# A change to a kernel

A Trainium2 kernel in raw Bass for eight cores. Each change is traced through the code before it is run; then its result is given, and at the end why.

## The inputs

From the reference program:

~~~python
D_MODEL = 1024
BATCH = 1
SEQ = 1024
DEPTH = 1
M_HEADS = 4
M_HEAD_DIM = 128
M_WIDTH = M_HEADS * M_HEAD_DIM
M_CONV = 4
M_CHUNK = 64
A_HEADS = 8
A_NOPE = 64
A_ROPE = 32
A_V = 64
A_QK = A_NOPE + A_ROPE
A_Q_RANK = 256
A_KV_RANK = 128
A_WIDTH = A_HEADS * A_V
ROPE_THETA = 10000.0
Q_BLOCK = 128
D_FF = ((8 * D_MODEL + 3 * 256 - 1) // (3 * 256)) * 256
NORM_EPS = 1e-6
IN_SIZES = (M_WIDTH, M_WIDTH, M_WIDTH, M_WIDTH, M_HEADS, M_HEADS,
            A_Q_RANK, A_KV_RANK, A_ROPE, D_MODEL, D_MODEL)
D_IN = sum(IN_SIZES)
kernel_name = "hybrid_mlstm_mla_gated_block"
_drawn_inputs = setup_inputs
def setup_inputs(seed: int = 0) -> dict:
    key = jax.random.key(seed)
    ks = jax.random.split(key, 24)
    f32 = jnp.float32
    nrm = lambda k, shape, s: jax.random.normal(k, shape, f32) * s
    gain = lambda k, shape: 1.0 + 0.02 * jax.random.normal(k, shape, f32)
    L = DEPTH
    x = jax.random.normal(ks[0], (BATCH, SEQ, D_MODEL), f32)
    c = jax.random.normal(ks[1], (BATCH, D_MODEL), f32)
    offs = jax.random.randint(ks[2], (BATCH, 1), 0, 1024, dtype=jnp.int32)
    positions = (offs + jnp.arange(SEQ, dtype=jnp.int32)[None, :]).astype(jnp.int32)
    return {
        "x": x,
        "c": c,
        "positions": positions,
        "w_ada": nrm(ks[3], (L, D_MODEL, 6 * D_MODEL), 0.5 * D_MODEL ** -0.5),
        "b_ada": nrm(ks[4], (L, 6 * D_MODEL), 0.02),
        "g_mix": gain(ks[5], (L, D_MODEL)),
        "w_in": nrm(ks[6], (L, D_MODEL, D_IN), D_MODEL ** -0.5),
        "conv_w": nrm(ks[7], (L, M_CONV, 2 * M_WIDTH), M_CONV ** -0.5),
        "conv_b": nrm(ks[8], (L, 2 * M_WIDTH), 0.02),
        "b_igate": nrm(ks[9], (L, M_HEADS), 0.1),
        "b_fgate": jnp.linspace(3.0, 6.0, M_HEADS, dtype=f32)[None, :] + nrm(ks[10], (L, M_HEADS), 0.1),
        "g_mhead": gain(ks[11], (L, M_WIDTH)),
        "g_q_lat": gain(ks[12], (L, A_Q_RANK)),
        "w_uq": nrm(ks[13], (L, A_Q_RANK, A_HEADS * A_QK), A_Q_RANK ** -0.5),
        "g_kv_lat": gain(ks[14], (L, A_KV_RANK)),
        "w_ukv": nrm(ks[15], (L, A_KV_RANK, A_HEADS * (A_NOPE + A_V)), A_KV_RANK ** -0.5),
        "w_branch_m": nrm(ks[16], (L, M_WIDTH, D_MODEL), M_WIDTH ** -0.5),
        "w_branch_a": nrm(ks[17], (L, A_WIDTH, D_MODEL), A_WIDTH ** -0.5),
        "w_out": nrm(ks[18], (L, D_MODEL, D_MODEL), D_MODEL ** -0.5),
        "g_ffn": gain(ks[19], (L, D_MODEL)),
        "w_ffn_in": nrm(ks[20], (L, D_MODEL, 2 * D_FF), D_MODEL ** -0.5),
        "w_ffn_out": nrm(ks[21], (L, D_FF, D_MODEL), D_FF ** -0.5),
        "g_final": gain(ks[22], (D_MODEL,)),
    }
def setup_inputs(seed=0):
    import zlib
    import numpy as np
    out = dict(_drawn_inputs(seed))
    spreads = {}
    factors = {'b_ada': 3.092,
     'g_mix': 8.0,
     'conv_b': 193.711,
     'b_igate': 64.0,
     'g_mhead': 30.894,
     'g_q_lat': 8.0,
     'w_uq': 3.002,
     'g_kv_lat': 8.0,
     'g_ffn': 8.0,
     'g_final': 23.348}
    for name, (base, spread) in spreads.items():
        noise = np.random.default_rng([zlib.crc32(name.encode()), seed]).standard_normal(out[name].shape)
        drawn = base * np.exp(spread * noise) if base else spread * noise
        out[name] = __import__('jax').numpy.asarray(drawn.astype(out[name].dtype))
    for name, factor in factors.items():
        out[name] = (out[name] * factor).astype(out[name].dtype)
    return out
~~~

## The kernel

This version passes the check below. Parts that the changes do not touch are left out, as marked.

~~~python
from contextlib import ExitStack
import numpy as np
import concourse.bass as bass
from concourse import mybir
F32, F32R, I32 = mybir.dt.float32, mybir.dt.float32r, mybir.dt.int32
ALU, ACT, AX = mybir.AluOpType, mybir.ActivationFunctionType, mybir.AxisListType
P = 128
BANK = 512
CORES = 8
S = 1024
D = 1024
NC = S // P
OWN = NC - 1
KT = D // P
MH, MD = 4, 128
MW = MH * MD
CONV = 4
VA = MD + 2
AH, NOPE, ROPE, AV = 8, 64, 32, 64
AQK = NOPE + ROPE
QR, KVR = 256, 128
AW = AH * AV
FF = ((8 * D + 3 * 256 - 1) // (3 * 256)) * 256
FT = FF // P
EPS = 1e-6
NEG = -1e30
HALO = P + CONV
C_K, C_V, C_O, C_I, C_F = MW, 2 * MW, 3 * MW, 4 * MW, 4 * MW + MH
C_QL = C_F + MH
C_KVL = C_QL + QR
C_KR = C_KVL + KVR
C_GATE = C_KR + ROPE
LKR, LF, LI, LW = KVR, KVR + ROPE, KVR + ROPE + MH, KVR + ROPE + 2 * MH
PW = 1024
P_KM, P_LV, P_V, P_QM, P_QL, P_OM, P_G, P_BM, P_BA, P_OUT, P_FI = 0, 4, 7, 11, 15, 17, 21, 37, 41, 45, 53
FB = FF // 256
P_FO = P_FI + 4 * FB
NPANEL = P_FO + FT
LVW, LVK, VW = LW + MD, 3, (MH - 1) * MD
RAW, XP, XRAW, SLOTS = 4, 4, 8, 4
NADA = 6 * KT
def run(first, n):
    return tuple(range(first, first + n))
def ada(first, n):
    return run(NPANEL + first, n)
LOAD_X = (*ada(0, 2), P_KM, *ada(2, 2))
LOAD_KEYS = (*ada(4, 2), P_KM + 1, *ada(6, 4), P_KM + 2, *ada(10, 2), P_KM + 3, *ada(12, 4))
XPIECES = KT // 2
PIECES = ((0, 0, 1), (1, 0, 1), (0, 1, 2), (1, 1, 2), *((k, 0, 2) for k in range(2, KT)))
POOL_LOW = tuple(n for n, (k, _, _) in enumerate(PIECES) if k in (3, 5, 7))
POOL_PANELS = run(P_KM + 1, 3)
LOAD_VALUES = (*run(P_LV, 3), *ada(16, 2), P_V, *run(P_QM, 4), *run(P_QL, 2), *ada(18, 4), P_V + 1, P_V + 2, *ada(22, 3), P_V + 3, *ada(25, 3),
               *run(P_OM, 4), *run(P_G, 4))
LOAD_GATES = (*run(P_G + 4, 4), *ada(28, 2), *run(P_G + 8, 4), *ada(30, 2))
LOAD_LAST_GATES = (*run(P_G + 12, 4), *ada(32, 2), *run(P_BM, 2))
LOAD_BRANCH = (*ada(34, 2), P_BM + 2, *ada(36, 2), P_BM + 3, *ada(38, 6), *run(P_BA, 4))
LOAD_TAIL = (*ada(44, 4), *run(P_OUT, NPANEL - P_OUT))
LOADS = ((run(0, RAW + XP), LOAD_X + LOAD_KEYS + LOAD_VALUES + LOAD_GATES), (run(0, RAW), LOAD_LAST_GATES),
         (run(0, RAW) + run(RAW + XP, XRAW), LOAD_BRANCH + LOAD_TAIL))
def places():
    where, last, turns, position = {}, {}, {}, 0
    for slots, loads in LOADS:
        for n in loads:
            slot = min(slots, key=lambda i: last[i][0] if i in last else -1)
            where[n] = (slot, turns.get(slot, 0), last[slot][1] if slot in last else None)
            last[slot] = (position, n)
            turns[slot] = turns.get(slot, 0) + 1
            position += 1
    return where
COLS = {}
# ... lines 71 to 73 left out
NCOLS = sum(n for _, n in COLS.values())
R_MH, R_BG = 0, MW
NROWS = R_BG + 2 * MH
K_ID, K_TMASK, K_TRIS, K_TRII, K_INV = 0, P, 2 * P, 3 * P, 4 * P
K_GMASK = K_INV + ROPE // 2
K_VALID, K_QVALID = K_GMASK + NC, K_GMASK + 2 * NC
NCONST = K_QVALID + HALO
VORDER = (3, 4, 5, 6, 7, 0, 1, 2)
WHERE = places()
SCALE = AQK ** -0.5
HALVES = (slice(0, BANK), slice(BANK, D))
TURN = (6.28125, 1.93500518798828125e-3, 3.0192172958656e-7)
MAGIC = 1.5 * 2.0 ** 23
# ... lines 87 to 104 left out
    def __init__(self, eng, sem, n=0):
        self.eng, self.sem, self.n = eng, sem, n
    def then(self, ins):
        ins.then_inc(self.sem, 1)
        self.n += 1
        return ins
    def wait(self):
        self.eng.wait_ge(self.sem, self.n)
def col(m, name, n=0):
    return m.cols[:, COLS[name][0] + n:COLS[name][0] + n + 1]
def kn(ap, k):
    return ap.rearrange("p (k n) -> p k n", k=k)
def bc(ap, n):
    return ap.unsqueeze(2).broadcast_to([ap.shape[0], ap.shape[1], n])
def width(n):
    return LVK * LVW if P_LV <= n < P_V else 2 * VW if P_V <= n < P_QM else PW
def raw(m, n):
    slot, w = WHERE[n][0], width(n)
    return m.raw[:, slot, 0:w] if slot < RAW else m.xp[:, slot - RAW, 0:w] if slot < RAW + XP else m.xraw[:, slot - RAW - XP, 0:w]
def landed(eng, m, n):
    slot, turn, _ = WHERE[n]
    earlier = 1 if RAW + XP <= slot < RAW + XP + 2 * XPIECES else 0
    eng.wait_ge(m.raw_landed[slot], 16 * (turn + earlier + 1))
def whole(n):
    return P_QM <= n < P_BM
def nth(n):
    return n if n < P_QM else n - (P_BM - P_QM)
def load(sp, m, n):
    slot, _, last = WHERE[n]
    if last is not None:
        if whole(last):
            sp.wait_ge(m.raw_used, last - P_QM + 1)
        elif last >= NPANEL:
            sp.wait_ge(m.ada_done, last - NPANEL + 1)
        else:
            sp.wait_ge(m.w_lo, nth(last) + 1)
    src = m.io.w_ada[n - NPANEL] if n >= NPANEL else m.io.panels[n, :, 0:width(n)]
    sp.dma_start(raw(m, n), src).then_inc(m.raw_landed[slot], 16)
def ada_dot(dve, m, i):
    w = raw(m, NPANEL + i)
    landed(dve, m, NPANEL + i)
    dve.scalar_tensor_tensor(out=w, in0=w, scalar=1.0, in1=m.csil[:, :], op0=ALU.mult, op1=ALU.mult,
                             accum_out=m.ada[:, i:i + 1]).then_inc(m.ada_done, 1)
def split_hi(act, m, n):
    landed(act, m, n)
    if nth(n) >= SLOTS:
        act.wait_ge(m.w_used, nth(n) - SLOTS + 1)
    act.activation(m.whi[:, nth(n) % SLOTS, 0:width(n)], raw(m, n), ACT.Copy).then_inc(m.w_hi, 1)
def split_lo(dve, m, n):
    dve.wait_ge(m.w_hi, nth(n) + 1)
    if nth(n) >= SLOTS:
        dve.wait_ge(m.w_used, nth(n) - SLOTS + 1)
    dve.tensor_tensor(m.wlo[:, nth(n) % SLOTS, 0:width(n)], raw(m, n), m.whi[:, nth(n) % SLOTS, 0:width(n)],
                      ALU.subtract).then_inc(m.w_lo, 1)
def panel(m, n, k):
    return kn(m.whi[:, nth(n) % SLOTS, 0:width(n)], k), kn(m.wlo[:, nth(n) % SLOTS, 0:width(n)], k)
def panel_ready(pe, m, n):
    pe.wait_ge(m.w_lo, nth(n) + 1)
def product(pe, out, lhs, rhs, start, stop):
    pe.matmul(out, lhs[0], rhs[0], start=start, stop=False)
    pe.matmul(out, lhs[0], rhs[1], start=False, stop=False)
    return pe.matmul(out, lhs[1], rhs[0], start=False, stop=stop)
def banks(m, n, w=BANK):
    return m.ps[:, n * BANK:n * BANK + w]
def whole_columns(pe, m, x, bank, n, k0, kn_, n0, start, stop):
    landed(pe, m, n)
    w = kn(raw(m, n), kn_)
    for k in range(kn_):
        mm = pe.matmul(banks(m, bank, n0), x[:, k0 + k, :], w[:, k, :], start=start and k == 0, stop=stop and k == kn_ - 1)
    mm.then_inc(m.raw_used, 1)
def stage_project(nc, m, io):
    with ExitStack() as ctx:
        alloc = lambda name, shape, dt=F32: ctx.enter_context(nc.sbuf_tensor(name, shape, dt))
        sem = lambda name: nc.alloc_semaphore(name)
# ... lines 179 to 189 left out
        sq = alloc("sq", [P, 2, QR])
        squares = temp.rearrange("p s (k n) -> p s k n", k=2)
        rot = m.gos[:, :].rearrange("p (a t n) -> p a t n", a=4, t=NC)
        u_late = m.u_late
# ... lines 194 to 198 left out
        c_landed = sem("c_landed")
        c_sig, c_sil, c_spread, c_ready = sem("c_sig"), sem("c_sil"), sem("c_spread"), sem("c_ready")
        sq_act, sq_dve, sq_used = (sem(n) for n in ("sq_act", "sq_dve", "sq_used"))
        ms_ready, rms_ready, rms_spread, rms_wide = (sem(n) for n in ("ms_ready", "rms_ready", "rms_spread", "rms_wide"))
        ready = sem("pool_ready")
        x_scaled, u_ready, u_wide, ulo_ready, ulo_pool = (sem(n) for n in ("x_scaled", "u_ready", "u_wide", "ulo_ready", "ulo_pool"))
# ... lines 205 to 212 left out
        def tokens(n):
            return slice(PIECES[n][1] * BANK, PIECES[n][2] * BANK)
        def low_ready(eng, n):
            mine = sum(i in POOL_LOW for i in range(n + 1))
            if n in POOL_LOW:
                eng.wait_ge(ulo_pool, mine)
            else:
                eng.wait_ge(ulo_ready, n + 1 - mine)
        def low_all_ready(eng):
            eng.wait_ge(ulo_ready, len(PIECES) - len(POOL_LOW))
            eng.wait_ge(ulo_pool, len(POOL_LOW))
        def on_sync(sp):
            sp.dma_start(csil[0:1, :], io.c).then_inc(c_landed, 16)
            def half_of_x(half):
                for j in range(XPIECES):
                    sp.dma_start(xs[:, 2 * j:2 * j + 2, half * BANK:(half + 1) * BANK], io.xt[half, j]).then_inc(x_landed[half * XPIECES + j], 16)
            half_of_x(0)
            sp.dma_start(m.ident, io.const[:, K_ID:K_ID + P]).then_inc(const_landed, 16)
            sp.dma_start(m.cols[:, :], io.cols).then_inc(cols_landed, 16)
            for n in LOAD_X:
                load(sp, m, n)
            half_of_x(1)
            for n in LOAD_KEYS:
                load(sp, m, n)
                if n == P_KM + 2:
                    sp.dma_start(m.const[:, P:NCONST], io.const[:, P:NCONST]).then_inc(const_landed, 16)
                    sp.dma_start(pos_i[:, :], io.positions).then_inc(pos_landed, 16)
            sp.dma_start(m.rows[:, :], io.rows.partition_broadcast(P)).then_inc(rows_landed, 16)
            for n in LOAD_VALUES:
                load(sp, m, n)
        def on_pool(pool):
            own = Count(pool, m.pool_own)
            pool.memset(m.ones[:, :], 1.0).then_inc(ready, 1)
            pool.memset(m.neghalf[:, :], -0.5).then_inc(ready, 1)
            for s in range(2):
                pool.memset(conv[:, s, 0:CONV], 0.0).then_inc(ready, 1)
            for half in range(2):
                pool.wait_ge(ms_ready, 4 * half + 4)
                pool.tensor_tensor(m.stat[:, NC + 4 * half:NC + 4 * half + 4], m.stat[:, 4 * half:4 * half + 4], m.neghalf[:, 0:4], ALU.pow).then_inc(rms_ready, 1)
            def u_low(n):
                k, c = PIECES[n][0], tokens(n)
                pool.wait_ge(u_wide, sum(i in POOL_LOW for i in range(n + 1)))
                pool.tensor_tensor(ulo[:, k, c], xs[:, k, c], uhi[:, k, c], ALU.subtract).then_inc(ulo_pool, 1)
            for n, i in enumerate(POOL_LOW):
                split_lo(pool, m, POOL_PANELS[n])
                u_low(i)
            pool.wait_ge(u_ready, len(PIECES))
            low_all_ready(pool)
            pool.memset(m.vaug[:, :, :, MD:VA], 1.0).then_inc(ready, 1)
            pool.tensor_tensor(u_late, uhi[:, :, S - HALO:S], ulo[:, :, S - HALO:S], ALU.add).then_inc(late_ready, 1)
            step = lambda ins: (own.then(ins), own.wait())
            inv = m.const[:, K_INV:K_INV + ROPE // 2].unsqueeze(1).broadcast_to([P, NC, ROPE // 2])
            part_of_turns = rot[:, 0:2, :, :].rearrange("p a t n -> p a (t n)")
            pool.wait_ge(pos_ready, 1)
            pool.wait_ge(const_landed, 32)
            for half in range(2):
                step(pool.tensor_tensor(kn(ang[:, half, :], NC), bc(pos[:, :], ROPE // 2), inv, ALU.mult))
# ... lines 270 to 277 left out
            pool.tensor_scalar(ang[:, :, :], ang[:, :, :], 3.1415925, -3.1415925, ALU.min, ALU.max).then_inc(ang_ready, 1)
            s = m.stat[:, 2 * NC:3 * NC]
            pool.wait_ge(lat_sq, NC)
            step(pool.tensor_scalar(s, s, 1.0 / KVR, EPS, ALU.mult, ALU.add))
            pool.tensor_tensor(m.stat[:, 3 * NC:4 * NC], s, m.neghalf[:, 0:NC], ALU.pow).then_inc(lat_rms, 1)
            s = m.stat[:, 4 * NC:4 * NC + 1]
            pool.wait_ge(ql_sq, 1)
            step(pool.tensor_scalar(s, s, 1.0 / QR, EPS, ALU.mult, ALU.add))
            pool.tensor_tensor(m.stat[:, 4 * NC + 1:4 * NC + 2], s, m.neghalf[:, 0:1], ALU.pow).then_inc(ql_rms, 1)
            m.pool_steps = own.n
        def on_act(act):
            own = Count(act, m.act_own)
            act.wait_ge(c_landed, 16)
            act.activation(crow, csil[0:1, :], ACT.Sigmoid).then_inc(c_sig, 1)
            def spread(half):
                act.wait_ge(rms_spread, half + 1)
                act.activation(rms[:, half * BANK:(half + 1) * BANK], banks(m, 1 + 2 * half), ACT.Copy).then_inc(rms_wide, 1)
            def high_part(n):
                k, c = PIECES[n][0], tokens(n)
                act.wait_ge(x_scaled, n + 1)
                act.activation(uhi[:, k, c], xs[:, k, c], ACT.Identity, bias=aff[:, KT + k:KT + k + 1]).then_inc(u_ready, 1)
                if n in POOL_LOW:
                    act.activation(xs[:, k, c], xs[:, k, c], ACT.Identity, bias=aff[:, KT + k:KT + k + 1]).then_inc(u_wide, 1)
            for i in range(2 * XPIECES):
                half, j = divmod(i, XPIECES)
                act.wait_ge(x_landed[i], 16)
                if i >= 2:
                    act.wait_ge(sq_used, i - 1)
                n = 1 if half == 0 else 2
                act.activation(squares[:, i % 2, 0:n, :], xs[:, 2 * j:2 * j + n, half * BANK:(half + 1) * BANK], ACT.Square).then_inc(sq_act, 1)
                if i == 1:
                    act.wait_ge(c_spread, 1)
                    for half, c in enumerate(HALVES):
                        act.activation(csil[:, c], banks(m, 4 + 2 * half), ACT.Copy).then_inc(c_ready, 1)
                if i == XPIECES - 1:
                    split_hi(act, m, P_KM)
                    spread(0)
                    high_part(0)
                    high_part(1)
            spread(1)
            for n in range(2, len(PIECES)):
                high_part(n)
                k = PIECES[n][0]
                if n >= 3 and k in (1, 3, 5):
                    split_hi(act, m, P_KM + (k + 1) // 2)
                if k == 6:
                    act.wait_ge(pos_landed, 16)
                    act.activation(pos[:, :], pos_i[:, :], ACT.Copy).then_inc(pos_ready, 1)
            def keys_in(t):
                act.wait_ge(*((km_done, t + 1) if t < 3 else (m.w_used, P_KM + 4)))
                if t >= 2:
                    act.wait_ge(conv_acc, t - 1)
                else:
                    act.wait_ge(ready, 4)
                    act.wait_ge(sq_used, 2 * XPIECES)
                act.activation(temp[:, t % 2, :], banks(m, 2 * t, S), ACT.Copy).then_inc(km_copied, 1)
            def conv_first(t):
                act.wait_ge(km_drained, t + 1)
                act.activation(m.kt[:, t, :], conv[:, t % 2, 1:1 + S], ACT.Identity, scale=col(m, "conv_w", MH + t), bias=col(m, "conv_b", MH + t)).then_inc(conv_tap, 1)
            def conv_silu(t):
                act.wait_ge(conv_acc, t + 1)
                act.activation(m.kt[:, t, :], m.kt[:, t, :], ACT.Silu).then_inc(m.kt_ready, 1)
            def latent(t):
                if t == 0:
                    act.wait_ge(ready, 5)
                act.wait_ge(*((lat_done, t + 1) if t < 7 else (m.w_used, P_V)))
                act.activation(m.lat[:, t, :], banks(m, t, LW), ACT.Copy).then_inc(lat_drained, 1)
                act.activation(m.vaug[:, t, 0, 0:MD], banks(m, t)[:, LW:LVW], ACT.Copy).then_inc(v0_drained, 1)
            def values(i):
                t = VORDER[i]
                act.wait_ge(*((v_done, i + 1) if i < 7 else (m.w_used, P_V + 4)))
                act.activation(m.vaug[:, t, 1:MH, 0:MD], kn(banks(m, t, VW), MH - 1), ACT.Copy).then_inc(m.v_drained, 1)
            def high(first, n):
                for p in range(first, first + n):
                    split_hi(act, m, p)
            high(P_LV, 3)
            keys_in(0)
# ... lines 355 to 370 left out
            for t in range(NC):
                if t >= 2:
                    act.wait_ge(lat_sq, t - 1)
                act.activation(sq[:, t % 2, 0:KVR], m.lat[:, t, 0:KVR], ACT.Square, accum_out=m.stat[:, 2 * NC + t:2 * NC + t + 1]).then_inc(lat_sq, 1)
            conv_silu(3)
            act.wait_ge(late_ready, 1)
# ... lines 377 to 380 left out
            act.wait_ge(lat_sq, NC)
            act.activation(sq[:, 0, :], m.qlat[:, :], ACT.Square, accum_out=m.stat[:, 4 * NC:4 * NC + 1]).then_inc(ql_sq, 1)
            act.wait_ge(g_ready, 1)
            own.then(act.activation(gt[:, :, :], gx[:, :, :], ACT.Abs))
# ... lines 385 to 390 left out
            for t in range(NC):
                act.activation(m.ckv[:, t, :], m.ckv[:, t, :], ACT.Copy, scale=m.stat[:, 3 * NC + t:3 * NC + t + 1]).then_inc(m.ckv_ready, 1)
            act.wait_ge(ang_ready, 1)
            act.activation(m.cs[:, :, :], ang[:, :, :], ACT.Sin).then_inc(sin_ready, 1)
            high(P_V + 2, 1)
            act.wait_ge(ql_rms, 1)
            act.activation(m.qlat[:, :], m.qlat[:, :], ACT.Copy, scale=m.stat[:, 4 * NC + 1:4 * NC + 2]).then_inc(m.qlat_ready, 1)
            high(P_V + 3, 1)
            act.wait_ge(conv_acc, 5)
# ... lines 400 to 402 left out
        def on_dve(dve):
            own = Count(dve, m.dve_own, m.dve_steps)
            def step(ins):
                own.then(ins)
                own.wait()
            dve.wait_ge(c_sig, 1)
            dve.tensor_tensor(crow, crow, csil[0:1, :], ALU.mult).then_inc(c_sil, 1)
            def dots(first, n):
                for i in range(first, first + n):
                    ada_dot(dve, m, i)
            def affine(k):
                dve.wait_ge(m.ada_done, 2 * k + 2)
                dve.tensor_tensor(aff[:, KT + k:KT + k + 1], m.ada[:, 2 * k:2 * k + 1], col(m, "b_sh1", k), ALU.add).then_inc(aff_ready, 1)
                dve.scalar_tensor_tensor(out=aff[:, k:k + 1], in0=m.ada[:, 2 * k + 1:2 * k + 2], scalar=col(m, "b_sc1", k), in1=col(m, "g_mix", k),
                                         op0=ALU.add, op1=ALU.mult).then_inc(aff_ready, 1)
            def scaled(n):
                k, c = PIECES[n][0], tokens(n)
                dve.wait_ge(rms_wide, PIECES[n][2])
                dve.wait_ge(aff_ready, 2 * k + 2)
                for j in range(PIECES[n][1], PIECES[n][2]):
                    dve.wait_ge(x_landed[j * XPIECES + k // 2], 16)
                dve.scalar_tensor_tensor(out=xs[:, k, c], in0=xs[:, k, c], scalar=aff[:, k:k + 1], in1=rms[:, c], op0=ALU.mult, op1=ALU.mult).then_inc(x_scaled, 1)
            def u_low(n):
                k, c = PIECES[n][0], tokens(n)
                dve.wait_ge(u_ready, n + 1)
                dve.scalar_tensor_tensor(out=ulo[:, k, c], in0=xs[:, k, c], scalar=aff[:, KT + k:KT + k + 1], in1=uhi[:, k, c],
                                         op0=ALU.add, op1=ALU.subtract).then_inc(ulo_ready, 1)
            def low(first, n):
                for p in range(first, first + n):
                    split_lo(dve, m, p)
            def mean_square(half):
                dve.wait_ge(sq_used, XPIECES * (half + 1))
                for t in range(4):
                    dve.tensor_scalar(m.stat[:, 4 * half + t:4 * half + t + 1], banks(m, 2 * t + 1)[:, half:half + 1], 1.0 / D, EPS, ALU.mult, ALU.add).then_inc(ms_ready, 1)
            for j in range(XPIECES):
                dve.wait_ge(x_landed[j], 16)
                if j >= 2:
                    dve.wait_ge(sq_used, j - 1)
                x = xs[:, 2 * j + 1, 0:BANK]
                dve.tensor_tensor(squares[:, j % 2, 1, :], x, x, ALU.mult).then_inc(sq_dve, 1)
            dve.wait_ge(cols_landed, 16)
            c = COLS["b_sc1"][0]
            dve.tensor_scalar(m.cols[:, c:c + 2 * KT], m.cols[:, c:c + 2 * KT], 1.0, None, ALU.add).then_inc(b_ready, 1)
            dve.wait_ge(c_ready, 2)
            dve.wait_ge(b_ready, 1)
            mean_square(0)
            dots(0, 2)
            affine(0)
            scaled(0)
            low(P_KM, 1)
            u_low(0)
            dots(2, 2)
            affine(1)
            scaled(1)
            u_low(1)
            mean_square(1)
            scaled(2)
            scaled(3)
            u_low(2)
            for n in range(4, len(PIECES)):
                k = PIECES[n][0]
                dots(2 * k, 2)
                affine(k)
                scaled(n)
                if n - 1 not in POOL_LOW:
                    u_low(n - 1)
            if len(PIECES) - 1 not in POOL_LOW:
                u_low(len(PIECES) - 1)
            def keys_in(t):
                dve.wait_ge(km_copied, t + 1)
                dve.wait_ge(const_landed, 32)
                last = kn(temp[:, t % 2, :], NC)[:, :, P - CONV + 1:P]
                dve.tensor_tensor(last, last, bc(m.const[:, K_VALID:K_VALID + NC], CONV - 1), ALU.mult).then_inc(km_drained, 1)
            def taps(t, out, src, width, first):
                for j in range(1, CONV):
                    w = col(m, "conv_w", j * 2 * MH + t)
                    ins = dve.scalar_tensor_tensor(out=out, in0=src[:, first + j:first + j + width], scalar=w, in1=out, op0=ALU.mult, op1=ALU.add)
                    if j < CONV - 1:
                        step(ins)
                return ins
            def keys_conv(t):
                dve.wait_ge(conv_tap, t + 1)
                dve.wait_ge(km_drained, t + 1)
                taps(MH + t, m.kt[:, t, :], conv[:, t % 2, :], S, 1).then_inc(conv_acc, 1)
            dve.wait_ge(ready, 4)
            dve.wait_ge(m.w_lo, P_LV)
            low(P_LV, 3)
            dots(16, 2)
            keys_in(0)
            keys_in(1)
# ... lines 493 to 498 left out
            keys_conv(3)
            dots(18, 2)
            dve.wait_ge(lat_drained, NC)
            dve.wait_ge(rows_landed, 16)
# ... lines 503 to 526 left out
            dve.sem_inc(m.lf_ready, 1)
            dots(20, 2)
            low(P_V + 1, 1)
            dve.wait_ge(sin_ready, 1)
# ... lines 531 to 537 left out
            dve.tensor_tensor(m.kr[:, :, ROPE // 2:ROPE], rot[:, 2, :, :], rot[:, 3, :, :], ALU.add).then_inc(m.kr_ready, 1)
            dots(22, 2)
            low(P_V + 2, 1)
            dots(24, 1)
            low(P_V + 3, 1)
            dots(25, 3)
            m.dve_steps = own.n
        def on_pe(pe):
            pe.wait_ge(ready, 4)
            pe.wait_ge(c_sil, 1)
            for half, c in enumerate(HALVES):
                mm = pe.matmul(banks(m, 4 + 2 * half), m.ones[0:1, :], crow[:, c], start=True, stop=True)
            mm.then_inc(c_spread, 1)
            def sum_squares(i):
                half, j = divmod(i, XPIECES)
                if i == 0:
                    pe.wait_ge(ready, 1)
                pe.wait_ge(sq_act, i + 1)
                if half == 0:
                    pe.wait_ge(sq_dve, j + 1)
                for k in range(2):
                    for t in range(4):
                        mm = pe.matmul(banks(m, 2 * t + 1)[:, half:half + 1], squares[:, i % 2, k, t * P:(t + 1) * P], m.ones[:, 0:1],
                                       start=j + k == 0, stop=j == XPIECES - 1 and k == 1)
                mm.then_inc(sq_used, 1)
            def spread(half):
                pe.wait_ge(const_landed, 16)
                pe.wait_ge(rms_ready, half + 1)
                for t in range(4):
                    mm = pe.matmul(banks(m, 1 + 2 * half)[:, t * P:(t + 1) * P], m.stat[:, NC + 4 * half + t:NC + 4 * half + t + 1].broadcast_to([P, P]), m.ident,
                                   start=True, stop=True)
                mm.then_inc(rms_spread, 1)
            u = lambda k, c0, w: (uhi[:, k, c0:c0 + w], ulo[:, k, c0:c0 + w])
            def keys(t, half, k):
                w = [x[:, k % 2, t * P:(t + 1) * P] for x in panel(m, P_KM + k // 2, 2)]
                return product(pe, banks(m, 2 * t + half), w, u(k, half * BANK, BANK), k == 0, k == KT - 1)
            for i in range(XPIECES):
                sum_squares(i)
            spread(0)
            for n, (k, first, last) in enumerate(PIECES):
                if n == 0:
                    panel_ready(pe, m, P_KM)
                    pe.wait_ge(c_ready, 2)
                elif k % 2 == 0 and k:
                    panel_ready(pe, m, P_KM + k // 2)
                if n == 1:
                    sum_squares(XPIECES)
                elif n == 2:
                    for i in range(XPIECES + 1, 2 * XPIECES):
                        sum_squares(i)
                    spread(1)
                    pe.wait_ge(rms_wide, 2)
                low_ready(pe, n)
                for t in range(4):
                    for half in range(first, last):
                        mm = keys(t, half, k)
                    if k == KT - 1 and t < 3:
                        mm.then_inc(km_done, 1)
                if k % 2 and last == 2:
                    mm.then_inc(m.w_used, 1)
            for g in range(2):
                for j in range(3):
                    if g == 0:
                        panel_ready(pe, m, P_LV + j)
                    w = panel(m, P_LV + j, LVK)
                    ks = range(LVK * j, min(LVK * (j + 1), KT))
                    for t in range(4 * g, 4 * g + 4):
                        if j == 0 and t % 2 == 0:
                            pe.wait_ge(km_drained, t // 2 + 1)
                        for k in ks:
                            mm = product(pe, banks(m, t, LVW), u(k, t * P, P), [x[:, k % LVK, :] for x in w], k == 0, k == KT - 1)
                        if j == 2 and t < NC - 1:
                            mm.then_inc(lat_done, 1)
                    if g:
                        mm.then_inc(m.w_used, 1)
            pe.wait_ge(late_ready, 1)
            for first in range(2):
                for j in range(4):
                    landed(pe, m, P_QM + j)
                    w = kn(raw(m, P_QM + j), 2)
                    for t in (first, first + 2):
                        if j == 0 and first == 0:
                            pe.wait_ge(v0_drained, t // 2 + 1)
                        for k in range(2):
                            mm = pe.matmul(banks(m, t // 2)[:, t % 2 * HALO:(t % 2 + 1) * HALO], w[:, k, t * P:(t + 1) * P], u_late[:, 2 * j + k, :],
                                           start=j + k == 0, stop=j == 3 and k == 1)
                    if first:
                        mm.then_inc(m.raw_used, 1)
# ... lines 626 to 640 left out
def stage_mix(nc, m, io):
    with ExitStack() as ctx:
        alloc = lambda name, shape, dt=F32: ctx.enter_context(nc.sbuf_tensor(name, shape, dt))
        sem = lambda name: nc.alloc_semaphore(name)
# ... lines 645 to 647 left out
        KH, KL, QL, ONE = 0, 2 * ROPE, ROPE, 3 * ROPE
# ... lines 649 to 679 left out
        def on_sync(sp):
            sp.wait_ge(m.w_used, P_QM)
            sp.dma_start(wuq[:, :, :], io.w_uq.rearrange("(k p) n -> p k n", p=P)).then_inc(w_landed, 16)
            sp.dma_start(wukt[:, :, :], io.w_ukt).then_inc(w_landed, 16)
            sp.dma_start(wuv[:, :, :], io.w_uv).then_inc(w_landed, 16)
            sp.dma_start(kmask, io.kmask).then_inc(w_landed, 16)
            for n in LOAD_GATES + LOAD_LAST_GATES:
                load(sp, m, n)
            sp.wait_ge(num_done, 1)
            for n in LOAD_BRANCH:
                load(sp, m, n)
        def on_pool(pool):
            pool.wait_ge(m.z_drained, 2)
            pool.wait_ge(m.rows_landed, 16)
            pool.tensor_tensor(m.gos[:, :], m.gos[:, :], m.rows[:, R_MH:R_MH + MW], ALU.mult).then_inc(gos_ready, 1)
            for t in range(NC):
                pool.wait_ge(st_ready, t + 1)
                pool.wait_ge(d_ready, t + 1)
                pool.tensor_tensor(st[:, t, :], st[:, t, :], dd[:, t % 4, :], ALU.mult).then_inc(sw_ready, 1)
            pool.wait_ge(var_ready, 1)
            pool.tensor_tensor(var[:, :], var[:, :], m.neghalf[:, 0:MH], ALU.pow).then_inc(rms_ready, 1)
        def on_act(act):
# ... lines 702 to 705 left out
            act.activation(eye[:, :], m.ident, ACT.Copy)
            act.activation(qr[ONE:ONE + 1, :, :], m.ones[ONE:ONE + 1, :].unsqueeze(1).broadcast_to([1, AH, P]), ACT.Copy).then_inc(mask_ready, 1)
            for half in range(2):
                act.wait_ge(ckvt_done, half + 1)
# ... lines 710 to 713 left out
            def scores_t(t):
                act.wait_ge(st_done, t + 1)
                act.activation(st[:, t, :], banks(m, 3), ACT.Copy, scale=MD ** -0.5).then_inc(st_ready, 1)
            def gate(i):
                act.wait_ge(m.raw_used, P_G + 4 * i + 4 - P_QM)
                act.activation(m.gsig[:, i * BANK:(i + 1) * BANK], banks(m, 1), ACT.Copy).then_inc(g_drained, 1)
            def decays(t):
                act.wait_ge(*((rb_ready, 1) if t < OWN else (rbm_ready, 1)))
                src = rb if t < OWN else rbm
                if t >= 4:
                    act.wait_ge(sw_ready, t - 3)
                for h in range(MH):
                    ins = act.activation(dd[:, t % 4, h * P:(h + 1) * P], src[:, h * P:(h + 1) * P], ACT.Exp, bias=a_[:, t, h:h + 1])
                ins.then_inc(d_ready, 1)
# ... lines 728 to 762 left out
            def turned(h):
                act.wait_ge(t_done, 2 * h + 1)
                if h >= 4:
                    act.wait_ge(pv_done, h // 2 - 1)
                act.activation(pt[:, 0:4, (h % 4) * P:(h % 4 + 1) * P], kn(banks(m, 4), 4), ACT.Copy).then_inc(t_act, 1)
            def latent_out(g):
                act.wait_ge(pv_done, g + 1)
                act.activation(olat[:, g, :], banks(m, 6, 2 * P), ACT.Copy, scale=col(m, "g_kv")).then_inc(olat_ready, 1)
# ... lines 771 to 793 left out
        def on_dve(dve):
            own = Count(dve, m.dve_own, m.dve_steps)
            def step(ins):
                own.then(ins)
                own.wait()
            def dots(first, n):
                for i in range(first, first + n):
                    ada_dot(dve, m, i)
# ... lines 802 to 848 left out
            def maxima(h):
                dve.wait_ge(sc_done, h + 1)
                step(dve.tensor_reduce(mx[:, h:h + 1], banks(m, 2 * (h % 2), S), AX.X, ALU.max))
                dve.tensor_scalar(nb[:, h:h + 1], mx[:, h:h + 1], -SCALE, None, ALU.mult).then_inc(nb_ready, 1)
            def turned(h):
                dve.wait_ge(t_done, 2 * h + 2)
                if h >= 4:
                    dve.wait_ge(pv_done, h // 2 - 1)
                dve.tensor_copy(pt[:, 4:8, (h % 4) * P:(h % 4 + 1) * P], kn(banks(m, 5), 4)).then_inc(t_dve, 1)
# ... lines 858 to 862 left out
            for h in range(AH):
# ... lines 864 to 878 left out
                if h == 5:
                    dve.wait_ge(ss_ready, MH)
                    step(dve.tensor_tensor(var[:, :], ss[:, :], den[:, :], ALU.mult))
                    dve.tensor_scalar(var[:, :], var[:, :], 1.0 / MD, EPS, ALU.mult, ALU.add).then_inc(var_ready, 1)
                    dve.wait_ge(rms_ready, 1)
                    dve.wait_ge(gos_ready, 1)
# ... lines 885 to 916 left out
            def gates(i, js):
                if js[0] == 0:
                    pe.wait_ge(*((g_drained, i) if i else (m.v_drained, 7)))
                    pe.wait_ge(m.own_ready, 1)
                for j in js:
                    whole_columns(pe, m, m.uown, 1, P_G + 4 * i + j, 2 * j, 2, BANK, j == 0, j == 3)
            def scores_t(t):
                if t == 0:
                    pe.wait_ge(m.z_drained, 2)
                    pe.wait_ge(m.qt_ready, 1)
                    pe.wait_ge(m.kt_ready, MH)
                else:
                    pe.wait_ge(st_ready, t)
                for h in range(MH):
                    mm = pe.matmul(banks(m, 3)[:, h * P:(h + 1) * P], m.kt[:, h, t * P:(t + 1) * P], m.qt[:, h, :], start=True, stop=True)
                mm.then_inc(st_done, 1)
# ... lines 933 to 1001 left out
            def turn(h):
                pe.wait_ge(e_ready, h + 1)
                if h == 0:
                    pe.wait_ge(num_ready, 2)
                for half in range(2):
                    if h:
                        pe.wait_ge(*((t_act, h) if half == 0 else (t_dve, h)))
                    for t in range(4 * half, 4 * half + 4):
                        mm = pe.transpose(banks(m, 4 + half)[:, (t % 4) * P:(t % 4 + 1) * P], prob[:, h % 2, t * P:(t + 1) * P], m.ident)
                    mm.then_inc(t_done, 1)
            def latent_out(g):
                pe.wait_ge(t_act, 2 * g + 2)
                pe.wait_ge(t_dve, 2 * g + 2)
                pe.wait_ge(*((olat_ready, g) if g else (qabs_split, 2)))
                for t in range(NC):
                    mm = pe.matmul(banks(m, 6, 2 * P), m.ckv[:, t, :], pt[:, t, (g % 2) * 2 * P:(g % 2 + 1) * 2 * P], start=t == 0, stop=t == NC - 1)
                mm.then_inc(pv_done, 1)
            def heads_out(g):
                pe.wait_ge(olat_ready, g + 1)
                for i in range(2):
                    h = 2 * g + i
                    mm = pe.matmul(banks(m, 7)[:, h * AV:(h + 1) * AV], olat[:, g, i * P:(i + 1) * P], wuv[:, h, :], start=True, stop=True)
                if g == AH // 2 - 1:
                    mm.then_inc(o_done, 1)
            def numerators():
                pe.wait_ge(sw_ready, NC)
                pe.wait_ge(m.v_drained, NC)
                for h in range(MH):
                    for t in range(NC):
                        mm = pe.matmul(banks(m, 4 + h // 2)[:, (h % 2) * 256:(h % 2) * 256 + VA], st[:, t, h * P:(h + 1) * P], m.vaug[:, t, h, :], start=t == 0, stop=t == NC - 1)
                mm.then_inc(num_done, 1)
# ... lines 1033 to 1046 left out
def stage_tail(nc, m, io):
    with ExitStack() as ctx:
        alloc = lambda name, shape, dt=F32: ctx.enter_context(nc.sbuf_tensor(name, shape, dt))
        sem = lambda name: nc.alloc_semaphore(name)
# ... lines 1051 to 1059 left out
        squares, var = alloc("squares", [P, D]), alloc("tail_var", [P, 2, 4])
# ... lines 1061 to 1070 left out
        def _(sp):
            for n in LOAD_TAIL:
                load(sp, m, n)
                if n == P_OUT + 4:
                    sp.dma_start(xown[:, :], io.x_own).then_inc(x_landed, 16)
                if n == P_FI + 4:
                    sp.dma_start(final[:, :], io.g_final.partition_broadcast(P)).then_inc(tail_landed, 16)
            for half, c in enumerate(HALVES):
                sp.wait_ge(out_ready, half + 1)
                sp.dma_start(io.out[:, c], hn[:, c]).then_inc(out_stored, 16)
            sp.wait_ge(out_stored, 32)
        @block.gpsimd
        def _(pool):
            for i in range(2):
                pool.wait_ge(var_ready, i + 1)
                pool.tensor_tensor(var[:, i, 3:4], var[:, i, 2:3], m.neghalf[:, 0:1], ALU.pow).then_inc(rms_ready, 1)
        @block.scalar
        def _(act):
# ... lines 1089 to 1091 left out
            def gate(i, g):
                act.wait_ge(gt_done, i + 1)
                act.activation(g[:, :], banks(m, 6, D), ACT.Copy).then_inc(gt_ready, 1)
# ... lines 1095 to 1103 left out
            for n in range(P_OUT + 4, P_FI + 4):
                split_hi(act, m, n)
                if n == P_OUT + 5:
                    gate(1, gt2)
            def sum_squares(i):
                for half, c in enumerate(HALVES):
                    act.wait_ge(h_ready, 2 * i + half + 1)
                    act.activation(squares[:, c], h[:, c], ACT.Square, accum_out=var[:, i, half:half + 1]).then_inc(sq_done, 1)
            sum_squares(0)
            for k in range(KT):
                act.wait_ge(u_ready, k + 1)
                act.activation(uhi[:, k, :], u2[:, k, :], ACT.Copy).then_inc(u_hi, 1)
            def hidden_hi(i):
                act.wait_ge(hid_turned, i + 1)
                act.activation(hhi[:, 2 * i:2 * i + 2, :], kn(banks(m, i % 2, 256), 2), ACT.Copy).then_inc(hid_hi, 1)
# ... lines 1119 to 1132 left out
        def _(dve):
            own = Count(dve, m.dve_own, m.dve_steps)
            def step(ins):
                own.then(ins)
                own.wait()
# ... lines 1138 to 1167 left out
            def residual(i, g, base):
                dve.wait_ge(gt_ready, i + 1)
                for half, c in enumerate(HALVES):
                    dve.wait_ge(*((m.w_used, nth((P_FI, NPANEL)[i])) if half else (half_done, i + 1)))
                    step(dve.tensor_tensor(ya[:, c], banks(m, 2, D)[:, c], g[:, c], ALU.mult))
                    dve.tensor_tensor(h[:, c], ya[:, c], base[:, c], ALU.add).then_inc(h_ready, 1)
                if i == 0:
                    split_lo(dve, m, P_FI + 1)
                dve.wait_ge(sq_done, 2 * i + 2)
                step(dve.tensor_tensor(var[:, i, 2:3], var[:, i, 0:1], var[:, i, 1:2], ALU.add))
                dve.tensor_scalar(var[:, i, 2:3], var[:, i, 2:3], 1.0 / D, EPS, ALU.mult, ALU.add).then_inc(var_ready, 1)
                dve.wait_ge(rms_ready, i + 1)
            dve.wait_ge(x_landed, 16)
            residual(0, gt1, xown[:, :])
            for c in HALVES:
                dve.tensor_scalar(hn[:, c], h[:, c], var[:, 0, 3:4], None, ALU.mult).then_inc(hn_ready, 1)
            def u_low(k):
                dve.wait_ge(u_hi, k + 1)
                dve.tensor_tensor(ulo[:, k, :], u2[:, k, :], uhi[:, k, :], ALU.subtract).then_inc(u_lo, 1)
# ... lines 1187 to 1196 left out
            def hidden_lo(i):
                dve.wait_ge(hid_hi, i + 1)
                dve.tensor_tensor(hlo[:, 2 * i:2 * i + 2, :], kn(banks(m, i % 2, 256), 2), hhi[:, 2 * i:2 * i + 2, :], ALU.subtract).then_inc(hid_lo, 1)
# ... lines 1200 to 1222 left out
            def gate(i):
                for k in range(KT):
                    mm = pe.matmul(banks(m, 6, D)[:, k * P:(k + 1) * P], m.gcol[:, i * KT + k:i * KT + k + 1].broadcast_to([P, P]), m.ident, start=True, stop=True)
                mm.then_inc(gt_done, 1)
            def half_panel(n, half, bank, x, k, start, stop):
                panel_ready(pe, m, n)
                return product(pe, banks(m, bank + half), [y[:, k, :] for y in x], [y[:, 0, half * BANK:(half + 1) * BANK] for y in panel(m, n, 1)], start, stop)
            def rows_panel(n, bank, x, k, start, stop):
                for half in range(2):
                    mm = half_panel(n, half, bank, x, k, start, stop)
                mm.then_inc(m.w_used, 1)
            def last_panels(first, x, blocks):
                for half in range(2):
                    for n in (blocks - 2, blocks - 1):
                        mm = half_panel(first + n, half, 2, x, n, False, n == blocks - 1)
                        if half:
                            mm.then_inc(m.w_used, 1)
                    if half == 0:
                        mm.then_inc(half_done, 1)
# ... lines 1242 to 1270 left out
            def turn_hidden(i):
                pe.wait_ge(hid_ready, i + 1)
                if i >= 2:
                    pe.wait_ge(hid_lo, i - 1)
                for k in range(2):
                    mm = pe.transpose(banks(m, i % 2)[:, k * P:(k + 1) * P], hid[:, i % 2, k * P:(k + 1) * P], m.ident)
                mm.then_inc(hid_turned, 1)
# ... lines 1278 to 1303 left out
def overlay(nc, *tensors):
    with ExitStack() as over:
        return [over.enter_context(nc.sbuf_tensor(*t)) for t in tensors]
def program(nc, io):
    with ExitStack() as ctx:
        m = Record()
        m.io = io
        alloc = lambda name, shape, dt=F32: ctx.enter_context(nc.sbuf_tensor(name, shape, dt))
        sem = lambda name: nc.alloc_semaphore(name)
# ... lines 1313 to 1315 left out
        m.w_hi, m.w_lo, m.w_used, m.raw_used, m.ada_done = (sem(n) for n in ("w_hi", "w_lo", "w_used", "raw_used", "ada_done"))
        m.const, m.cols, m.ones = alloc("const", [P, NCONST]), alloc("cols", [P, NCOLS]), alloc("ones", [P, P])
        m.ident = m.const[:, K_ID:K_ID + P]
        m.stat, m.neghalf = alloc("stat", [P, 5 * NC]), alloc("neghalf", [P, NC])
# ... lines 1320 to 1331 left out
        m.ps = ctx.enter_context(nc.psum_tensor("ps", [P, 8 * BANK], F32))
        with ExitStack() as mid:
            tmp = lambda name, shape, dt=F32: mid.enter_context(nc.sbuf_tensor(name, shape, dt))
# ... lines 1335 to 1348 left out
            m.xraw = ctx.enter_context(nc.sbuf_tensor("xraw", [P, XRAW, PW], F32, side="right"))
# ... lines 1350 to 1352 left out
            def _(sp):
                project[0](sp)
                mix[0](sp)
            @block.gpsimd
            def _(pool):
                project[1](pool)
                mix[1](pool)
            @block.scalar
            def _(act):
                project[2](act)
                mix[2](act)
            @block.vector
            def _(dve):
                project[3](dve)
                mix[3](dve)
            @block.tensor
            def _(pe):
                project[4](pe)
                mix[4](pe)
        stage_tail(nc, m, io)
def weight_panels(w_in, w_branch_m, w_branch_a, w_out, w_ffn_in, w_ffn_out):
    def blocks(w, k, n):
        return list(w.reshape(-1, k, P, n).transpose(0, 2, 1, 3).reshape(-1, P, k * n))
# ... lines 1376 to 1388 left out
def ada_pieces(w):
    first = [np.stack([w[:, n * D:(n + 1) * D] for n in (a, a + 1)], axis=1).reshape(D, 2, KT, P).transpose(2, 1, 3, 0) for a in (0, 3)]
    rest = [w[:, a * D:(a + 1) * D].T.reshape(KT, P, D) for a in (2, 5)]
    return np.concatenate([x.reshape(-1, P, D) for x in first + rest])
def build(nc, args, out):
    io = Record()
    io.panels, io.w_ada, io.c, io.cols, io.rows, io.g_final = (args[n] for n in ("panels", "w_ada", "c", "cols", "rows", "g_final"))
    io.w_uq, io.w_ukt, io.w_uv = (args[n] for n in ("w_uq", "w_ukt", "w_uv"))
    io.xt, io.x_own, io.positions, io.const, io.kmask = (args[n] for n in ("xt", "x_own", "positions", "const", "kmask"))
    io.out = out
    program(nc, io)
def kernel(**inputs):
# ... lines 1401 to 1415 left out
    for core in range(CORES):
# ... lines 1417 to 1423 left out
    args = {name: nc.dram_tensor(f"in_{name}", v.shape, mybir.dt.from_np(v.dtype), kind="ExternalInput").ap() for name, v in maps[0].items()}
    out = nc.dram_tensor("out_rows", (P, D), F32, kind="ExternalOutput").ap()
# ... lines 1426 to 1429 left out
~~~

## The check

Each version is built for the chip and then run in the instruction-level simulator with its race detector on. The run must end, and the outputs must be finite and agree with the reference within bounds. A version can fail by a data race, a semaphore race, a deadlock, NaN or inf, wrong values, a read of memory that it has not written, or a refusal by the build. The simulator fills memory that was never written with NaN and refuses most reads of bytes that still belong to an earlier tile. The race detector takes semaphore waits and drains, with what follows from them, as order. Queue order serves between TensorE's matmuls and transposes, except in the row-tile case below; on another engine it does not order a compute instruction's write after an earlier compute instruction's read, whatever the distance. It also counts as data races, when nothing orders them, two engines on one PSUM bank and 32-partition quadrant, reads included; two matmuls from different row tiles of one tiling mode into one bank and quadrant; and two Pool instructions in which different Q7 cores both read or both write the same 16 partitions, the cores being counted from each operand's start partition. A wait on an engine's compute instruction covers its earlier compute instructions. Most reads of SBUF or PSUM bytes last written under another tensor's name are refused, padding included.

## Change 1, to the kernel above

~~~diff
--- before.py
+++ after.py
@@ -46,7 +46,7 @@
 LOAD_X = (*ada(0, 2), P_KM, *ada(2, 2))
 LOAD_KEYS = (*ada(4, 2), P_KM + 1, *ada(6, 4), P_KM + 2, *ada(10, 2), P_KM + 3, *ada(12, 4))
 XPIECES = KT // 2
-PIECES = ((0, 0, 1), (1, 0, 1), (0, 1, 2), (1, 1, 2), *((k, 0, 2) for k in range(2, KT)))
+PIECES = tuple((k, 0, 2) for k in range(KT))
 POOL_LOW = tuple(n for n, (k, _, _) in enumerate(PIECES) if k in (3, 5, 7))
 POOL_PANELS = run(P_KM + 1, 3)
 LOAD_VALUES = (*run(P_LV, 3), *ada(16, 2), P_V, *run(P_QM, 4), *run(P_QL, 2), *ada(18, 4), P_V + 1, P_V + 2, *ada(22, 3), P_V + 3, *ada(25, 3),
@@ -229,9 +229,9 @@
             half_of_x(0)
             sp.dma_start(m.ident, io.const[:, K_ID:K_ID + P]).then_inc(const_landed, 16)
             sp.dma_start(m.cols[:, :], io.cols).then_inc(cols_landed, 16)
+            half_of_x(1)
             for n in LOAD_X:
                 load(sp, m, n)
-            half_of_x(1)
             for n in LOAD_KEYS:
                 load(sp, m, n)
                 if n == P_KM + 2:
@@ -309,17 +309,15 @@
                     act.wait_ge(c_spread, 1)
                     for half, c in enumerate(HALVES):
                         act.activation(csil[:, c], banks(m, 4 + 2 * half), ACT.Copy).then_inc(c_ready, 1)
-                if i == XPIECES - 1:
-                    split_hi(act, m, P_KM)
+                if i == XPIECES + 1:
                     spread(0)
-                    high_part(0)
-                    high_part(1)
+            split_hi(act, m, P_KM)
             spread(1)
-            for n in range(2, len(PIECES)):
+            for n in range(len(PIECES)):
                 high_part(n)
                 k = PIECES[n][0]
-                if n >= 3 and k in (1, 3, 5):
-                    split_hi(act, m, P_KM + (k + 1) // 2)
+                if k in (0, 2, 4):
+                    split_hi(act, m, P_KM + 1 + k // 2)
                 if k == 6:
                     act.wait_ge(pos_landed, 16)
                     act.activation(pos[:, :], pos_i[:, :], ACT.Copy).then_inc(pos_ready, 1)
@@ -446,23 +444,14 @@
             dve.wait_ge(c_ready, 2)
             dve.wait_ge(b_ready, 1)
             mean_square(0)
+            mean_square(1)
             dots(0, 2)
             affine(0)
             scaled(0)
             low(P_KM, 1)
-            u_low(0)
-            dots(2, 2)
-            affine(1)
-            scaled(1)
-            u_low(1)
-            mean_square(1)
-            scaled(2)
-            scaled(3)
-            u_low(2)
-            for n in range(4, len(PIECES)):
-                k = PIECES[n][0]
-                dots(2 * k, 2)
-                affine(k)
+            for n in range(1, len(PIECES)):
+                dots(2 * n, 2)
+                affine(n)
                 scaled(n)
                 if n - 1 not in POOL_LOW:
                     u_low(n - 1)
@@ -571,22 +560,17 @@
             def keys(t, half, k):
                 w = [x[:, k % 2, t * P:(t + 1) * P] for x in panel(m, P_KM + k // 2, 2)]
                 return product(pe, banks(m, 2 * t + half), w, u(k, half * BANK, BANK), k == 0, k == KT - 1)
-            for i in range(XPIECES):
+            for i in range(2 * XPIECES):
                 sum_squares(i)
-            spread(0)
+                if i == XPIECES:
+                    spread(0)
+            spread(1)
             for n, (k, first, last) in enumerate(PIECES):
                 if n == 0:
-                    panel_ready(pe, m, P_KM)
                     pe.wait_ge(c_ready, 2)
-                elif k % 2 == 0 and k:
+                    pe.wait_ge(rms_wide, 2)
+                if k % 2 == 0:
                     panel_ready(pe, m, P_KM + k // 2)
-                if n == 1:
-                    sum_squares(XPIECES)
-                elif n == 2:
-                    for i in range(XPIECES + 1, 2 * XPIECES):
-                        sum_squares(i)
-                    spread(1)
-                    pe.wait_ge(rms_wide, 2)
                 low_ready(pe, n)
                 for t in range(4):
                     for half in range(first, last):
~~~

### Trace

1. The diff, hunk by hunk.
 - `PIECES` goes from ten entries to eight, `(k, 0, 2)` for k = 0..7, so `POOL_LOW` becomes n = 3, 5, 7.
 - `on_sync`: `half_of_x(1)` moves ahead of `LOAD_X` (buffer `xs`, semaphores `x_landed[4..7]`, `raw_landed`).
 - `on_act`: `spread(0)` moves to i == 5. `split_hi(P_KM)` follows the square loop, `high_part` runs over all eight pieces, and the panel splits move to k = 0, 2, 4 (`rms`, `uhi`, `whi`, `rms_wide`, `w_hi`).
 - `on_dve`: `mean_square(1)` directly follows `mean_square(0)`. The pieces then run in one loop (`stat`, `ms_ready`, `aff`, `ulo`, `w_lo`).
 - `on_pe`: all eight `sum_squares` run first, with `spread(0)` after i == 4, then `spread(1)`. Keys then start after `c_ready` 2 and `rms_wide` 2 (banks 0..7, `sq_used`, `rms_spread`).

2. `PIECES` counts. `x_scaled`, `u_ready` and the sum `ulo_ready + ulo_pool` reach eight. DVE issues `u_low` for n = 0, 1, 2, 4, 6, which is five. `low_all_ready` waits for `len(PIECES) - len(POOL_LOW)` = 5 and 3. PE at n = 4 waits `ulo_ready` 5 - 1 = 4, met by pieces 0, 1, 2, 4. At n = 7 it waits `ulo_pool` 3. `scaled(n)` waits `rms_wide` 2 and both `x_landed[k//2]` and `x_landed[4 + k//2]`. These counts agree.

3. Sync order. The moved `half_of_x(1)` carries no wait, so it cannot block. The loads keep their relative order, so `places()` gives the same slots. The first eight loads fill slots 0..7: ada 0, ada 1, `P_KM`, ada 2, 3, 4, 5, `P_KM + 1`. Ada 6 then reuses slot 0 and waits `ada_done` 1, given by `dots(0, 2)`. Ada 8 reuses slot 2 and waits `w_lo` 1. No block arises here.

4. Progress of the square phase. ACT i = 4 waits `sq_used` 3, and i = 5 waits `sq_used` 4. Then `spread(0)` on ACT waits `rms_spread` 1. PE posts that after `rms_ready` 1, which Pool posts after `ms_ready` 4. DVE's `mean_square(0)` needs `sq_used` 4 and `c_ready` 2, and the latter is posted by ACT at i == 1. PE's own `sum_squares(4)`, ahead of `spread(0)`, needs `sq_act` 5, which ACT posts before its `spread(0)`. Afterwards ACT i = 6 waits `sq_used` 5, already given. The chain has no cycle.

5. Bank use in that phase. `sum_squares(i)` writes `banks(m, 2 * t + 1)[:, half:half + 1]` for t = 0..3: banks 1, 3, 5 and 7, on 128 partitions, column 0 for half 0 and column 1 for half 1. DVE reads column 0 with `banks(m, 2 * t + 1)[:, half:half + 1]` in `mean_square(0)`. Is PE's `sum_squares(4)` ordered after that read?
 - In the old text it stood at n == 1. That is behind `spread(0)`, whose `pe.wait_ge(rms_ready, half + 1)` needs `ms_ready` 4, so all four reads were done.
 - In the new text `sum_squares(4)` waits only `pe.wait_ge(sq_act, 5)`; the `sq_dve` wait is for half 0 only.
 - `sq_act` 5 comes from ACT's i = 4 square, which waits `x_landed[4]` and `sq_used` 3. ACT's earlier waits are `c_spread` 1, `c_landed`, `x_landed` and lower counts of `sq_used`. `c_spread` reaches back to DVE's `c_sil`, long before `mean_square(0)`.
 - `mean_square(0)` starts from `dve.wait_ge(sq_used, 4)`, which `sum_squares(3)` satisfies. Nothing in it waits for `sq_used` 5 either.
 So neither direction is ordered. A PE write and a VectorE read meet in each of banks 1, 3, 5 and 7, in the same quadrants. The columns differ (1 against 0), but the Trainium skill's page on PSUM states that a different address in the same bank and quadrant still collides and asks for guarding by bank and quadrant. This is a data race under the check's rule.

6. Bank 1 after `spread(0)`. PE `spread(0)` writes bank 1 columns 0..511 and posts `rms_spread` 1. ACT then copies `banks(m, 1)` into `rms[:, 0:512]` and posts `rms_wide` 1. Does PE wait for that copy before `sum_squares(5)`? `sum_squares(5)` waits `sq_act` 6. ACT posts that with its i = 5 square, which sits ahead of its `spread(0)` copy. `pe.wait_ge(rms_wide, 2)` now stands after both spreads, at n == 0. So `sum_squares(5)` may write column 1 of bank 1 while ACT reads the bank. This is a second race, and it also touches a byte that the copy reads. For `sum_squares(6)`, `sq_act` 7 does come after the ACT copy in ACT order, and a wait on an engine's compute instruction covers its earlier compute instructions, so only i = 5 is exposed.

7. Values, if the races were ignored. `sum_squares(4)` puts the first partial of half 1 in column 1 of bank 1. `spread(0)` then overwrites columns 0..127 and, with four `start=True` matmuls, clears the bits of the bank each time; after t = 3 only columns 384..511 have the bit set. `sum_squares(5)` uses `start=False`, finds column 1 clear and overwrites. The Trainium skill's PSUM page states this accumulate-or-overwrite behaviour. The i = 4 sum for tokens 512..639 is therefore lost, so `stat[:, 4]` and the scale of those tokens would be wrong on every schedule. Banks 3, 5 and 7 keep their sums, since `spread(0)` touches bank 1 alone.

8. Bank 3 and the keys. `spread(1)` writes bank 3 after `rms_ready` 2, hence after `ms_ready` 8 and all reads of column 1. Keys into banks 1 and 3 wait `rms_wide` 2. Banks 5 and 7 are free by `rms_ready` 2, and banks 4 and 6 by `c_ready` 2. This part closes.

9. Who increments `w_lo` first? DVE does `low(P_KM, 1)` after `scaled(0)`. ACT now splits `P_KM + 1` right after `high_part(0)`, which waits only `x_scaled` 1. Pool's `split_lo(P_KM + 1)` waits `w_hi` 2 and increments `w_lo`. Nothing orders it behind DVE's split of `P_KM`, so PE's `panel_ready(pe, m, P_KM)`, a wait for 1, can be met by either increment. Formerly the ACT split came at n = 3, behind `scaled(3)` and so behind DVE's `low(P_KM, 1)`. This is a semaphore race, but it is met later, after both spreads and `scaled(0)`.

10. Some parts of `on_act`, `on_dve` and `on_pe` are left out, but those gaps lie after or outside this opening phase, and the lines used here are printed.

11. Ranking. The earliest fault is step 5: unordered PE writes by `sum_squares(4)` against DVE reads by `mean_square(0)` in banks 1, 3, 5 and 7. Step 6 adds PE against ACT in bank 1. Next come the lost partial sum of step 7 and the `w_lo` race of step 9. The forecast is a failure by data race on PSUM banks.

Verdict before the run: it fails with a data race (chance of passing: 2 in 100).

### Result

The version failed with a data race.

~~~text
PsumBankConflict: PSUM bank conflict (core 0): DVE READ(ps) and the earlier PE WRITE(ps) both use PSUM bank 1, partitions 0-31, and nothing orders them: the earlier instruction is PE instruction #39 and engine DVE is only synchronized with PE instructions through #34.
Prior Instruction I-1212 :  PE Matmult out=[dt.float32@ps_set+513:[[4096, 128], [1, 1]]] in=[dt.float32@ones_set:[[128, 128], [1, 1]], dt.float32@conv_set+516:[[2056, 128], [1, 128]]] start_tensor_calc=False stop_tensor_calc=False tile_size=(128, 128) tile_position=(0, 0) 
Current Instruction I-710 : DVE TensorScalarPtr wait:S[sq_used]>=4 out=[dt.float32@stat_set:[[40, 128], [1, 1]]] in=[dt.float32@ps_set+512:[[4096, 128], [1, 1]], 0.0009765625, 0.000001] op0=AluOpType.mult reverse0=False op1=AluOpType.add reverse1=False apply_transpose=False is_tensor_scalar_addr=False is_scalar_tensor_tensor=False is_tensor_tensor_scan=False negate_second_output=False  update:S[ms_ready]++1
~~~

## Trying a fix

Step 5 names this fault: PE #39, ps+513, is a matmul of `sum_squares(4)`, while `mean_square(0)` reads ps+512, synchronized only through #34. `spread(0)` and `rms_wide` 1 must precede it, curing steps 6 and 7; the panel split returns behind `high_part(1)` for step 9.

~~~diff
--- before.py
+++ after.py
@@ -317,6 +317,6 @@
                 high_part(n)
                 k = PIECES[n][0]
-                if k in (0, 2, 4):
-                    split_hi(act, m, P_KM + 1 + k // 2)
+                if k in (1, 3, 5):
+                    split_hi(act, m, P_KM + (k + 1) // 2)
                 if k == 6:
                     act.wait_ge(pos_landed, 16)
@@ -562,7 +562,8 @@
                 return product(pe, banks(m, 2 * t + half), w, u(k, half * BANK, BANK), k == 0, k == KT - 1)
             for i in range(2 * XPIECES):
-                sum_squares(i)
                 if i == XPIECES:
                     spread(0)
+                    pe.wait_ge(rms_wide, 1)
+                sum_squares(i)
             spread(1)
             for n, (k, first, last) in enumerate(PIECES):
~~~

`rms_ready` 1 covers the four column 0 reads and `rms_wide` 1 covers the bank 1 copy, before any half 1 partial exists. ACT reaches `spread(0)` with `sq_used` 4, so the new wait closes no cycle. `x_scaled` 2 follows DVE's split of `P_KM`, which orders `w_lo`; the load of `P_KM + 3` needs only `w_lo` 2. The remaining risk is an overlay in left-out lines, and it looks small. Chance of passing: 90 in 100.

The patched version passed the check.

The run confirms that the patched version passes the check and that the new wait blocks nothing; it was not run on a chip. The patch cures the fault. It gives up the overlap of `sum_squares(4)` with `mean_square(0)` and that of `sum_squares(5)` with ACT's copy of bank 1, and takes back the earlier panel splits. Only the `P_KM + 1` split needs that, since Pool orders the later `w_lo` counts itself. Neither hunk was tested alone.

## Why change 1 failed

The rule that decides is that two engines may not access one PSUM bank and quadrant with nothing ordering them, whatever the columns. It stands in the check and in the Trainium skill's PSUM page. In the kernel before the change, `spread(0)` came ahead of `sum_squares(4)`, and its wait for `rms_ready` 1 implied `ms_ready` 4, so the reads were done.

A chip could be harmed too: by that page, accesses that overlap in time raise an error and mostly return wrong data to the reader.

The trace in hindsight. Step 5 decided it: it named the engines, the banks and the missing wait. The failing run settles only that pair. It does not test step 6 (ACT's copy of bank 1 against `sum_squares(5)`), step 7 (the partial sum in bank 1 lost to `spread(0)`) or step 9 (`w_lo`). The code supports all three, step 7 together with the PSUM page.

The patched version has none of them. No half 1 sum starts before `spread(0)` and ACT's copy are done, which removes steps 6 and 7. ACT splits `P_KM + 1` after its wait for `x_scaled` 2, which DVE posts behind its own split of `P_KM`; that removes step 9. Its pass does not show that each of the three would have failed alone. Step 10 rested on left-out lines, but no blamed line is among them.

To carry over. When matmuls are moved ahead of a step whose wait implied that another engine had finished reading, recheck every PSUM bank and quadrant they write for pending readers in any column, and for partial sums still being accumulated, whose written-bits a later `start=True` matmul there would clear or whose data it would overwrite.
